# A change to a kernel

A Trainium2 kernel in raw Bass. Each change is traced through the code before it is run; then its result is given, and at the end why.

## The inputs

From the reference program:

~~~python
D_MODEL = 1024
BATCH = 1
SEQ = 1024
DEPTH = 1
CHUNK = 64
GDN_HEADS = 4
GDN_HEAD_DIM = 128
GDN_WIDTH = GDN_HEADS * GDN_HEAD_DIM
GDN_CONV = 4
SWA_HEADS = 8
SWA_KV_HEADS = 2
SWA_HEAD_DIM = 64
SWA_WIDTH = SWA_HEADS * SWA_HEAD_DIM
SWA_KV_WIDTH = SWA_KV_HEADS * SWA_HEAD_DIM
SWA_WINDOW = 128
SWA_WIN_CHUNKS = SWA_WINDOW // CHUNK
MIX_WIDTH = GDN_WIDTH + SWA_WIDTH
IN_SIZES = (3 * GDN_WIDTH, GDN_WIDTH, GDN_HEADS, GDN_HEADS, SWA_WIDTH, SWA_KV_WIDTH, SWA_KV_WIDTH)
IN_WIDTH = 4 * GDN_WIDTH + 2 * GDN_HEADS + SWA_WIDTH + 2 * SWA_KV_WIDTH
PEER_HEADS = 8
PEER_N_KEYS = 128
PEER_N_EXPERTS = PEER_N_KEYS * PEER_N_KEYS
PEER_QUERY_DIM = 256
PEER_HALF = PEER_QUERY_DIM // 2
PEER_TOPK = 16
PEER_TOKEN_BLOCK = 128
DEEPNORM_ALPHA = (2.0 * DEPTH) ** 0.25
DEEPNORM_BETA = (8.0 * DEPTH) ** -0.25
LN_EPS = 1e-5
RMS_EPS = 1e-6
L2_EPS = 1e-6
kernel_name = 'hybrid_gdn_swa_sink_peer_deepnorm'
_drawn_inputs = setup_inputs
def setup_inputs(seed: int = 0) -> dict:
    key = jax.random.key(seed)
    ks = jax.random.split(key, 18)
    f32 = jnp.float32
    L = DEPTH
    nrm = lambda k, shape, s: jax.random.normal(k, shape, f32) * s
    x = jax.random.normal(ks[0], (BATCH, SEQ, D_MODEL), f32)
    w_in = nrm(ks[1], (L, D_MODEL, IN_WIDTH), D_MODEL ** -0.5)
    gdn_conv_w = nrm(ks[2], (L, GDN_CONV, 3 * GDN_WIDTH), GDN_CONV ** -0.5)
    gdn_a_log = jnp.log(jax.random.uniform(ks[3], (L, GDN_HEADS), f32, 1.0, 16.0))
    dt = jnp.exp(jax.random.uniform(ks[4], (L, GDN_HEADS), f32, math.log(1e-3), math.log(1e-1)))
    gdn_dt_bias = dt + jnp.log(-jnp.expm1(-dt))
    gdn_norm_w = 1.0 + nrm(ks[5], (L, GDN_HEAD_DIM), 0.02)
    swa_sinks = nrm(ks[6], (L, SWA_HEADS), 0.5)
    w_out = nrm(ks[7], (L, MIX_WIDTH, D_MODEL), DEEPNORM_BETA * MIX_WIDTH ** -0.5)
    ln1_g = 1.0 + nrm(ks[8], (L, D_MODEL), 0.02)
    ln1_b = nrm(ks[9], (L, D_MODEL), 0.02)
    peer_wq = nrm(ks[10], (L, D_MODEL, PEER_HEADS * PEER_QUERY_DIM), D_MODEL ** -0.5)
    peer_k1 = nrm(ks[11], (L, PEER_HEADS, PEER_N_KEYS, PEER_HALF), PEER_HALF ** -0.5)
    peer_k2 = nrm(ks[12], (L, PEER_HEADS, PEER_N_KEYS, PEER_HALF), PEER_HALF ** -0.5)
    peer_u = nrm(ks[13], (L, PEER_N_EXPERTS, D_MODEL), D_MODEL ** -0.5)
    peer_v = nrm(ks[14], (L, PEER_N_EXPERTS, D_MODEL), DEEPNORM_BETA)
    ln2_g = 1.0 + nrm(ks[15], (L, D_MODEL), 0.02)
    ln2_b = nrm(ks[16], (L, D_MODEL), 0.02)
    return {'x': x, 'w_in': w_in, 'gdn_conv_w': gdn_conv_w, 'gdn_a_log': gdn_a_log,
            'gdn_dt_bias': gdn_dt_bias, 'gdn_norm_w': gdn_norm_w, 'swa_sinks': swa_sinks,
            'w_out': w_out, 'ln1_g': ln1_g, 'ln1_b': ln1_b, 'peer_wq': peer_wq,
            'peer_k1': peer_k1, 'peer_k2': peer_k2, 'peer_u': peer_u, 'peer_v': peer_v,
            'ln2_g': ln2_g, 'ln2_b': ln2_b}
def setup_inputs(seed=0):
    import zlib
    import numpy as np
    out = dict(_drawn_inputs(seed))
    spreads = {}
    factors = {'gdn_norm_w': 3.111, 'swa_sinks': 8.0, 'ln2_g': 2.864, 'ln2_b': 2.858}
    for name, (base, spread) in spreads.items():
        noise = np.random.default_rng([zlib.crc32(name.encode()), seed]).standard_normal(out[name].shape)
        drawn = base * np.exp(spread * noise) if base else spread * noise
        out[name] = __import__('jax').numpy.asarray(drawn.astype(out[name].dtype))
    for name, factor in factors.items():
        out[name] = (out[name] * factor).astype(out[name].dtype)
    return out
~~~

## The kernel

This version passes the check below. Parts that the changes do not touch are left out, as marked.

~~~python
from collections import namedtuple
from contextlib import ExitStack, contextmanager
import concourse.bass as bass
import numpy as np
from concourse import mybir
F32 = mybir.dt.float32
F32R = mybir.dt.float32r
BF16 = mybir.dt.bfloat16
U32 = mybir.dt.uint32
ALU = mybir.AluOpType
ACT = mybir.ActivationFunctionType
AX = mybir.AxisListType.X
P = 128
T = 1024
D = 1024
NT = T // P
KC = D // P
# ... lines 18 to 22 left out
PH = 8
TOPK = 16
NK = 128
HALF = 512
TG = 64
ALPHA = 2.0 ** 0.25
LN_EPS = 1e-5
RMS_EPS = 1e-6
L2_EPS = 1e-6
MASKED = -1e30
REPLACED = -3e38
TAIL = 4
AHEAD_R = PH + TAIL
NS = 4
TS = NS * P
TD = T - TS
ND = TD // P
AHEAD_G = TD // TG
# ... lines 41 to 47 stand in the diff
C_IOTA = C_N
C_TRIU = C_IOTA + 128
C_NEG, C_ONES, C_UNIT, C_LEVEL = C_TRIU + 128, C_TRIU + 256, C_TRIU + 384, C_TRIU + 448
C_ALL = C_LEVEL + (LEVELS - 1) * 64
def constants():
    c = np.zeros((P, C_ALL), np.float32)
    i, j = np.arange(P)[:, None], np.arange(P)[None, :]
    c[:, C_ID:C_ID + 128] = i == j
    c[:, C_TRIU:C_TRIU + 128] = i <= j
    c[:, C_NEG:C_NEG + 128] = np.where(j >= i, 0.0, MASKED)
    c[:, C_ONES:C_ONES + 128] = 1.0
    c[:, C_ONE] = 1.0
    c[:, C_UNIT:C_UNIT + 64] = i % 64 == j[:, 0:64]
    for n in range(LEVELS - 1):
        bi, bj = (i % 64) >> n, j[:, 0:64] >> n
        c[:, C_LEVEL + 64 * n:C_LEVEL + 64 * (n + 1)] = np.where((bi % 2 == 1) & (bj == bi - 1), -1.0, 0.0)
    c[:, C_IOTA:C_IOTA + 128] = j
    c[:, C_IOTA16:C_IOTA16 + 16] = np.arange(16)
    c[:, C_EPS + 0] = LN_EPS
    c[:, C_EPS + 1] = RMS_EPS
    c[:, C_EPS + 2] = L2_EPS
    c[:, C_EPS + 3] = L2_EPS * P
    return c
def window_masks():
    q = np.arange(P)[:, None] // 64
    k = np.arange(2 * P)[None, :] // 64
    m = np.where((k == q + 1) | (k == q + 2), 0.0, MASKED).astype(np.float32)
    out = np.stack([m] * NT)
    out[0, :, :P] = MASKED
# ... lines 77 to 82 stand in the diff
Engines = namedtuple("Engines", "sync tensor scalar vector gpsimd")
Mixer = namedtuple("Mixer", "sync sync_last tensor_first tensor scalar_first scalar vector gpsimd turn x1_high x1_low "
                            "last_root last_norm last_affine over wq_in x_lo x1_done x1_out tick")
Front = namedtuple("Front", "sync tensor tensor_last scalar scalar_last vector gpsimd stored tok_stored pad_stored mm evac exps lengths_in silu")
@contextmanager
def stage_semaphores(nc):
    used = {}
    def sem(name):
        handle = nc.alloc_semaphore(name)
        used[handle.num] = handle
        return handle
    yield sem
    nc.clear_and_free_semaphores(list(used.values()))
    nc.all_engine_barrier()
def project(nc, sem, io, scr, ba, small, cst, mats, sides, psum, x1s, x1d, hold, ids, w0, first_in):
    with ExitStack() as ctx:
        def sb(name, shape, dt=F32):
            return ctx.enter_context(nc.sbuf_tensor(name, shape, dt))
# ... lines 101 to 252 left out
        def channels_plain(act, b):
# ... lines 254 to 256 left out
            nc.scalar.activation(out[s][:], ps[s].rearrange("p h t -> p (h t)"), ACT.Copy).then_inc(evac[s], 1)
            if b + 2 < N_BLK:
                split_w(act, n + 1, s, order_of(b) + 1)
        def split_w(act, n, s, done):
            act.wait_ge(w_in[s], 16 * (n + 1))
            act.wait_ge(mm[s], done)
            nc.scalar.activation(wh[s][:], wr[s][:], ACT.Copy).then_inc(w_hi[s], 1)
        def scalar(act):
            act.wait_ge(zeroed, 4)
            def split_part(q, dst):
                act.wait_ge(part_in[q % 2], 16 * (q // 2 + 1))
                nc.scalar.activation(dst, part[q % 2][:, 0:dst.shape[-1]], ACT.Copy).then_inc(part_hi, 1)
# ... lines 269 to 273 left out
            def channels(i, s):
                act.wait_ge(mm[s], i + 1)
                act.wait_ge(conv_done[s], i)
                nc.scalar.activation(raw[s][:, 3:3 + T], ps[s].rearrange("p h t -> p (h t)"),
                                     ACT.Copy).then_inc(evac[s], 1)
# ... lines 279 to 292 left out
            for t in range(NT):
# ... lines 294 to 300 left out
                nc.scalar.activation(svt[s][:], ps[s][:, 1, z1:z1 + P], ACT.Copy)
                nc.scalar.activation(ba[:, t, :], ps[s][:, 1, z1 + P:TOK // 2], ACT.Copy).then_inc(evac[s], 1)
# ... lines 303 to 317 left out
            nc.scalar.activation(rowT[:], psum[0:NT * 2 * GH, 5, 0:P], ACT.Copy).then_inc(prep["rowT"], 1)
# ... lines 319 to 434 left out
def mix_tokens(nc, sem, io, scr, small, cst, mats, sides, psum, x1s, x1d, hold, ids, w0, first_in, front, front_sems):
    with ExitStack() as ctx:
        def sb(name, shape, dt=F32):
            return ctx.enter_context(nc.sbuf_tensor(name, shape, dt))
# ... lines 439 to 447 left out
        lng = sb("m_lng", [P, D])
        lnb = sb("m_lnb", [P, D])
# ... lines 450 to 456 left out
        xt = [hold[:, 6, :], sb("m_xt1", [P, D])]
# ... lines 458 to 491 left out
        ln_in = sem("ln_in")
# ... lines 493 to 513 left out
        def load(sp, c, s, first=0):
# ... lines 515 to 529 left out
        def store(sp, c, s, more=True):
# ... lines 531 to 534 left out
        def sync(sp):
# ... lines 536 to 554 left out
            sp.dma_start(lng[:], io["ln1_g"].partition_broadcast(P)).then_inc(ln_in, 16)
            sp.dma_start(lnb[:], io["ln1_b"].partition_broadcast(P)).then_inc(ln_in, 16)
# ... lines 557 to 753 left out
        def turn(pe, t):
# ... lines 755 to 761 left out
            elif TURNED[t] == 3:
# ... lines 763 to 780 left out
        def scalar(act):
# ... lines 782 to 788 left out
            def scale_probs(c, half):
                act.wait_ge(S["rec"], 2 * c + half + 1)
                for a in range(4 * half, 4 * half + 4):
                    last = nc.scalar.activation(sc[:, a, :], sc[:, a, :], ACT.Copy, scale=mx[:, 3, a:a + 1])
                last.then_inc(S["p_nrm"], 1)
            def evacuate_probs(c, half):
                act.wait_ge(S["p_tr"], 2 * c + half + 1)
                nc.scalar.activation(pT[:, 4 * half:4 * half + 4].rearrange("p a k q -> p (a k q)"), ATT,
                                     ACT.Copy).then_inc(S["p_ev"], 1)
            def begin_u(d):
                act.wait_ge(S["t1T"], d + 1)
                nc.scalar.activation(tu[:, 1], begin_bank(d), ACT.Copy).then_inc(S["u1"], 1)
            def split_wout(k):
                act.wait_ge(wout_in[k % 2], 16 * (k // 2 + 1))
                nc.scalar.activation(wout[0][:, k, :], wout_raw[k % 2][:], ACT.Copy).then_inc(wout_hi, 1)
            def body(c, i, s, before, after):
# ... lines 805 to 824 left out
                nc.scalar.activation(uu[:], bank(1), ACT.Copy).then_inc(S["u_ev"], 1)
# ... lines 826 to 837 left out
                nc.scalar.activation(mixT[s][0][:, GH:, :], bank(4), ACT.Copy).then_inc(S["ma"], 1)
                act.wait_ge(S["ogT"], now)
                nc.scalar.activation(mixT[s][0][:, 0:GH, :], bank(1), ACT.Copy).then_inc(S["mg"], 1)
            begin_u(0)
            tiles(body)
        def x1_high(act, t):
# ... lines 844 to 846 left out
            nc.scalar.activation(x1_part(t, 0), x_ps[TURNED[t]], ACT.Copy).then_inc(x_hi, 1)
# ... lines 848 to 868 left out
        def vector(dve):
# ... lines 870 to 927 left out
            def body(c, i, s, before, after):
# ... lines 929 to 934 left out
                for n in range(LV):
# ... lines 936 to 956 left out
                    elif n == LV - 2:
# ... lines 958 to 1027 left out
        def gpsimd(pool):
            pool.wait_ge(ln_in, 32)
# ... lines 1030 to 1039 left out
def retrieve(nc, sem, io, scr, cst, psum, x1s, x1d, hold, w0, key1, key2, gate, mixer):
    with ExitStack() as ctx:
        def sb(name, shape, dt=F32):
            return ctx.enter_context(nc.sbuf_tensor(name, shape, dt))
        kk = [sb(f"r_kk{s}", [P, NK]) for s in range(2)]
# ... lines 1045 to 1058 left out
        ur = sb("r_ur", [P, KC, P])
        uh = [sb("r_uh0", [P, KC, P], F32R), uh1]
        rest = sb("r_rest", [P, NT, NK])
        top = [sb(f"r_top{s}", [P, NT, TOPK]) for s in range(2)]
        sc = [sb(f"r_sc{s}", [P, NT, NK]) for s in range(2)]
# ... lines 1064 to 1082 left out
        u_in, u_hi, u_lo = sem("r_u_in"), sem("r_u_hi"), sem("r_u_lo")
        h_mm = [sem(f"r_h_mm{n}") for n in range(2)]
        gelu = [sem(f"r_gelu{n}") for n in range(2)]
        h_out = [sem(f"r_h_out{n}") for n in range(2)]
        q_first, qe_first, s_first, se_first = ([sem(f"r_first_{n}{s}") for s in range(2)] for n in "q qe s se".split())
        kk_in = [sem(f"r_kk{s}") for s in range(2)]
        half_done = [sem(f"r_half{s}") for s in range(2)]
        searching, mi1 = sem("r_search_step"), sem("r_index1")
        turned2 = sem("r_top2_in_psum")
        c_new, sorting = sem("r_cand_new"), sem("r_cand_sort_step")
        g_sub, g_exp, g_step, g_out = (sem(f"r_gate_{n}") for n in "sub exp step out".split())
        p_step = sem("r_pos_step")
        p_ready = [sem(f"r_pos_ready{v}") for v in range(2)]
        pool_step = sem("r_pick_step")
        last_step = [sem(f"r_last_step{s}") for s in range(2)]
        p_square = sem("r_pick_square")
        p_diff = [sem(f"r_pick_diff{s}") for s in range(2)]
        p_match = [sem(f"r_pick_match{s}") for s in range(2)]
        picked_all = [sem(f"r_picked{v}") for v in range(2)]
# ... lines 1102 to 1108 stand in the diff
            def head(h):
                for s in range(2):
                    sp.wait_ge(w_lo[s], h)
                    sp.dma_start(wr[s][:], io["wq"][2 * h + s]).then_inc(w_in[s], 16)
                load_u(h)
                for s in range(2):
                    sp.wait_ge(s_mm[s], h)
                    sp.dma_start(kk[s][:], io["keysT"][2 * h + s]).then_inc(kk_in[s], 16)
            sp.wait_ge(mixer.over, NT)
            load_u(0)
            for s in range(2):
                sp.dma_start(kk[s][:], io["keysT"][s]).then_inc(kk_in[s], 16)
            mixer.sync_last(sp)
            for h in range(1, PH):
                head(h)
                store_hidden(h - 1)
            load_u(PH)
            store_hidden(PH - 1)
            for b in range(PH + 1, AHEAD_R):
                load_u(b)
                if b > PH + 1:
                    store_hidden(b - 2)
            for b in range(AHEAD_R - 2, AHEAD_R):
                store_hidden(b)
            for n in range(2):
                sp.wait_ge(h_out[n], 16 * AHEAD_R // 2)
            sp.wait_ge(mixer.x1_out, 16 * NT)
        def tensor(pe):
# ... lines 1137 to 1210 left out
            for b in range(PH, AHEAD_R):
                for part in range(2):
                    hidden(b, part)
        def scalar(act):
            def weights(h, sides=(0, 1)):
                for s in sides:
                    act.wait_ge(w_in[s], 16 * h)
                    act.wait_ge(q_mm[s], h)
                    nc.scalar.activation(wh[s][:], wr[s][:], ACT.Copy).then_inc(w_hi[s], 1)
            def split_u(b, v):
                act.wait_ge(u_in, 16 * (b + 1))
                act.wait_ge(h_mm[v], b // 2)
                nc.scalar.activation(uh[v][:], ur[:], ACT.Copy).then_inc(u_hi, 1)
# ... lines 1224 to 1228 left out
            def scores(h, v, more=True):
                for s in range(2):
                    act.wait_ge(q_mm[s], h + 1)
                    act.wait_ge(s_mm[s], h)
                    nc.scalar.activation(qT[s][:], q_ps[s].rearrange("p b t -> p (b t)"), ACT.Copy).then_inc(q_ev[s], 1)
# ... lines 1234 to 1236 left out
                for s in range(2):
# ... lines 1238 to 1241 left out
                    nc.scalar.activation(sc[s].rearrange("p t n -> p (t n)"),
                                         s_ps.rearrange("p b n -> p (b n)"), ACT.Copy).then_inc(s_ev[s], 1)
# ... lines 1244 to 1253 left out
            for s in range(2):
                act.wait_ge(mixer.wq_in[s], 16)
                nc.scalar.activation(wh[s][:], wr[s][:], ACT.Copy).then_inc(w_hi[s], 1)
            split_u(0, 0)
            def query_half(s, n):
                act.wait_ge(q_mm[s] if n else q_first[s], 1)
                nc.scalar.activation(qT[s][:, n * HALF:(n + 1) * HALF], q_ps[s][:, n, :],
                                     ACT.Copy).then_inc(q_ev[s] if n else qe_first[s], 1)
            def scores_half(s, n):
                act.wait_ge(s_mm[s] if n else s_first[s], 1)
                nc.scalar.activation(sc[s][:, 4 * n:4 * n + 4, :].rearrange("p t n -> p (t n)"), s_ps[:, n, :],
                                     ACT.Copy).then_inc(s_ev[s] if n else se_first[s], 1)
# ... lines 1266 to 1303 left out
        def vector(dve):
            def split_u(b, v):
                dve.wait_ge(u_hi, b + 1)
                nc.vector.tensor_tensor(ul[v][:], ur[:], uh[v][:].bitcast(F32), ALU.subtract).then_inc(u_lo, 1)
# ... lines 1308 to 1332 left out
            def head(i, v, more=True):
# ... lines 1334 to 1344 left out
                for s in range(2):
# ... lines 1346 to 1349 left out
                    if n == 2 * PH - 1:
                        split_u(AHEAD_R - 2, 0)
# ... lines 1352 to 1375 left out
                if not more:
                    split_u(AHEAD_R - 1, 1)
# ... lines 1378 to 1440 left out
        def gpsimd(pool):
# ... lines 1442 to 1445 left out
            def split_u(b, v):
                pool.wait_ge(u_hi, b + 1)
                nc.gpsimd.tensor_tensor(ul[v][:], ur[:], uh[v][:].bitcast(F32), ALU.subtract).then_inc(u_lo, 1)
# ... lines 1449 to 1484 left out
def build_gates(nc, sem, io, scr, cst, psum, key1, key2, gate, x1d, hold, pickT, id_u, id_v, hs, v_landed):
    with ExitStack() as ctx:
        def sb(name, shape, dt=F32):
            return ctx.enter_context(nc.sbuf_tensor(name, shape, dt))
# ... lines 1489 to 1495 left out
        one1 = [sb(f"g_one{s}", [P, R, NK]) for s in range(2)]
        one2 = [sb(f"g_two{s}", [P, R, NK]) for s in range(2)]
        gt = [sb(f"g_tile{s}", [P, NK, TG]) for s in range(2)]
        iota = sb("g_iota", [P, NK])[:, :]
        iota_in = sem("g_iota_in")
        ur = sb("g_ur", [P, KC, P])
# ... lines 1502 to 1504 left out
        u_in, u_hi, u_lo = sem("g_u_in"), sem("g_u_hi"), sem("g_u_lo")
# ... lines 1506 to 1521 left out
        with nc.Block() as block:
            @block.tensor
            def _(pe):
# ... lines 1525 to 1535 left out
                for q in range(STEPS):
# ... lines 1537 to 1542 left out
                    for n in range(R):
                        if n % 4 == 0:
                            pe.wait_ge(evac[n // 4], q)
                        last = nc.tensor.matmul(psum[:, n // 4, (n % 4) * NK:(n % 4 + 1) * NK],
# ... lines 1547 to 1563 left out
            def _(dve):
                def split_u(b):
                    dve.wait_ge(u_hi, b + 1)
                    nc.vector.tensor_tensor(ul[:], ur[:], uh[:].bitcast(F32), ALU.subtract).then_inc(u_lo, 1)
# ... lines 1568 to 1576 left out
                nc.vector.scalar_tensor_tensor(idf[:], key1[:, 0:NS, :], float(NK), key2[:, 0:NS, :],
# ... lines 1578 to 1583 left out
                for q in range(STEPS):
# ... lines 1585 to 1594 left out
                    nc.vector.tensor_tensor(one1[s][:], iota.unsqueeze(1).broadcast_to([P, R, NK]),
                                            pickT[:, 0, q * R:(q + 1) * R].unsqueeze(2).broadcast_to([P, R, NK]),
# ... lines 1597 to 1625 left out
            def _(act):
                def pick_rows(t):
                    act.wait_ge(tr, t + 1)
                    nc.scalar.activation(pickT[:, 3, t * P:(t + 1) * P], psum[:, 5 + 2 * (t % 2), 2 * P:3 * P], ACT.Copy, scale=-1.0)
                    nc.scalar.activation(pickT[:, 0:3, t * P:(t + 1) * P],
                                         psum[:, 5 + 2 * (t % 2), 0:3 * P].rearrange("p (n t) -> p n t", n=3),
                                         ACT.Copy).then_inc(tr_ev, 1)
# ... lines 1633 to 1654 left out
                for b in range(TD // TG):
                    act.wait_ge(u_in, 16 * (b + 1))
                    act.wait_ge(h_mm, b)
                    nc.scalar.activation(uh[:], ur[:], ACT.Copy).then_inc(u_hi, 1)
                    act.wait_ge(stored[b % 2], 16 * (b // 2))
                    for r in range(PER):
                        q = PER * b + r
                        for n in range(4):
                            act.wait_ge(mm[q % 2], (q // 2) * 4 + n + 1)
                            nc.scalar.activation(gt[b % 2][:, :, r * R + 4 * n:r * R + 4 * n + 4].rearrange("p k t -> p t k"),
                                                 psum[:, n, :].rearrange("p (t k) -> p t k", t=4),
                                                 ACT.Copy).then_inc(evac[n], 1)
                        if q + 2 < STEPS:
                            hot(q + 2)
                    act.wait_ge(h_mm, b + 1)
                    act.wait_ge(h_out[b % 2], 16 * (b // 2))
                    nc.scalar.activation(act_out[b % 2][:], psum[:, 6 + b % 2, :], ACT.Gelu).then_inc(gelu, 1)
            def store(sp, b):
                sp.wait_ge(evac[3], (b + 1) * PER)
                sp.dma_start(scr["G"][:, :, b].rearrange("g p j t -> p g (j t)"),
                             gt[b % 2].rearrange("p (g j) t -> p g (j t)", j=2)).then_inc(stored[b % 2], 16)
                sp.wait_ge(gelu, b + 1)
                sp.dma_start(scr["hidden"][AHEAD_R + b], act_out[b % 2][:]).then_inc(h_out[b % 2], 16)
            @block.sync
            def _(sp):
                sp.dma_start(iota, io["consts"][:, C_IOTA:C_IOTA + NK]).then_inc(iota_in, 16)
# ... lines 1681 to 1687 stand in the diff
                        for t in range(1, NS):
                            sp.dma_start(xs[:, t, :], scr["x1"][t * P:(t + 1) * P, :]).then_inc(x_in[1], 16)
                    if b:
                        store(sp, b - 1)
                store(sp, TD // TG - 1)
                sp.wait_ge(x_in[1], 16 * (NS - 1))
                for n in range(2):
                    sp.wait_ge(stored[n], 16 * (TD // TG // 2))
                    sp.wait_ge(h_out[n], 16 * (TD // TG // 2))
def spread(first, last, count, slots):
    table = {}
    for n in range(count):
        at = first + n * (last - first) / count
        g = int(at)
        table.setdefault((g, int((at - g) * slots)), []).append(n)
    return table
def experts(nc, sem, io, scr, cst, psum, x1d, hold, id_u, id_v, gate_s, hs, v_landed, out):
    with ExitStack() as ctx:
        def sb(name, shape, dt=F32):
            return ctx.enter_context(nc.sbuf_tensor(name, shape, dt))
        NG = NK // 2
        SHORT = AHEAD // 2
        Q = 2 * ND
        U_SLOTS, V_SLOTS = 8, 4
        xs = hold[:, 0:NS, :]
# ... lines 1713 to 1724 stand in the diff
        av = [sb(f"e_a{j}", [P, TD]) for j in range(2)]
        aT = sb("e_aT", [P, P])
        column = sb("e_column", [P, 32 * (4 * Z_RING + 1)])
        centres = column[:, 31:31 + 128 * Z_RING].rearrange("p (m w) -> p m w", w=32)
        st = sb("f_st", [P, NT, 2, 6])
        mv = sb("f_mv", [P, NT, 2])
        root = sb("f_root", [P, NT])
# ... lines 1732 to 1740 stand in the diff
        v_hi = [sem(f"v_hi{j}") for j in range(2)]
        v_lo = [sem(f"v_lo{j}") for j in range(2)]
        h_mm = [sem(f"h_mm{j}") for j in range(2)]
        gelu = [sem(f"gelu{j}") for j in range(2)]
        a_mul = [sem(f"a_mul{j}") for j in range(2)]
        a_hi = [sem(f"a_hi{j}") for j in range(2)]
        a_lo = [sem(f"a_lo{j}") for j in range(2)]
        y_mm = sem("y_mm")
        y_add = [sem(f"y_add{b}") for b in range(4)]
        y_last = sem("y_last")
        x1_in = sem("x1_in")
        u_landed = [sem(f"u_row_landed{n}") for n in range(U_RING)]
        s_landed = [sem(f"last_row_landed{n}") for n in range(U_RING - 1 + V_RING)]
        dotted = sem("u_row_dotted")
        weighted = sem("v_rows_weighted")
        scaled, summed = sem("last_rows_scaled"), sem("last_row_summed")
        cleared, centred = sem("column_cleared"), sem("column_centred")
        s_gelu, s_gated, s_turned, s_ready, s_added = (sem(f"s_{n}") for n in "gelu gated turned ready added".split())
# ... lines 1759 to 1762 left out
        KEEP = PHASE[NS - 1]
# ... lines 1764 to 1766 left out
            return (2, 6, 3, 7, 2, 4, 3, 5)[q]
        dots = {}
        for s in range(NS - 1):
            done_by = PHASE[s + 1] - (1.0 if s < NS - 2 else 0.25)
            for at, ks in spread(max(PHASE[s] - 1.0, 0.0), done_by, P, U_SLOTS).items():
                dots[at] = [P * s + k for k in ks]
        steps = {}
        for s in range(NS - 1):
            for at, ns in spread(PHASE[s] + 0.5, PHASE[s + 1] - 0.1, 32, V_SLOTS).items():
                steps[at] = [32 * s + n for n in ns]
        STEPS = 32 * (NS - 1)
        sums = spread(PHASE[NS - 1] + 0.25, PHASE[NS], P, U_SLOTS)
        sum_ring = u_ring[1:] + v_ring
        S_RING = len(sum_ring)
        totals = (xs[:, NS - 1, :], u_ring[0][:])
        steps_of = {g: [n for c in range(V_SLOTS) for n in steps.get((g, c), [])] for g in range(NG)}
        def rows_of(t):
            return xs[:, t, :] if t < NS else y[:, t - NS, :]
# ... lines 1785 to 1818 stand in the diff
                for j, src in enumerate(("ln2_g", "ln2_b")):
                    sp.wait_ge(u_lo[j], NG - SHORT)
                    sp.dma_start(ur[j].rearrange("p k e -> p (k e)"), io[src].partition_broadcast(P)).then_inc(u_in[j], 16)
                for t in range(NT):
                    if t < NT - 2:
                        sp.wait_ge(done, t + 1)
                    else:
                        sp.wait_ge(done_last, t - NT + 3)
                    sp.dma_start(out[0, t * P:(t + 1) * P, :], rows_of(t)).then_inc(stored, 16)
                sp.wait_ge(stored, 16 * NT)
            @block.gpsimd
            def _(pool):
                def gather_u(n):
                    s, k = 1 + n // P, n % P
                    if n >= U_RING:
                        pool.wait_ge(dotted, n - U_RING + 1)
                    pool.indirect_dma_start(out=u_ring[n % U_RING][:], out_offset=None, in_=io["u"],
                                            in_offset=bass.IndirectOffsetOnAxis(ap=id_u[:, s, k:k + 1], axis=0)
# ... lines 1837 to 1845 left out
                def gather_last(n):
                    if n >= S_RING:
                        pool.wait_ge(summed, n - S_RING + 1)
                    elif n < U_RING - 1:
# ... lines 1850 to 1860 left out
                order += [(u_at[P * (NS - 1) - U_RING + n + 1], PHASE[NS - 1], 2, n, 0) for n in range(U_RING - 1)]
                for _, _, side, n, j in sorted(order):
                    if side == 0:
                        gather_u(n)
                    elif side == 1:
# ... lines 1866 to 1870 left out
                for t in range(NT - 2):
                    if t == 0:
                        pool.wait_ge(u_in[1], ln_in)
# ... lines 1874 to 1876 left out
            def _(pe):
                def hidden(g, j):
                    pe.wait_ge(u_hi[j], g - SHORT + 1)
                    pe.wait_ge(u_lo[j], g - SHORT + 1)
                    pe.wait_ge(gelu[j], g - SHORT)
# ... lines 1882 to 1887 left out
                def values(g, q0, q1):
                    s = g % 2
                    if q0 == 0:
                        for j in range(2):
                            pe.wait_ge(v_hi[j], g + 1)
                            pe.wait_ge(v_lo[j], g + 1)
                            pe.wait_ge(a_hi[j], g + 1)
                            pe.wait_ge(a_lo[j], g + 1)
                    for q in range(q0, q1):
# ... lines 1897 to 1900 left out
                        elif q % 2 == 0 and g == NG - 1 and q >= 4:
                            pe.wait_ge(y_last, q - 3)
                        elif q % 2 == 0:
                            pe.wait_ge(y_add[q // 2 % 2], 2 * g + q // 4)
                        else:
                            first, final = g == KEEP, g == NG - 1
                            if first and q // 2 < 2:
                                pe.wait_ge(s_added, 2 * (NS - 1))
                            elif first:
# ... lines 1910 to 1913 left out
                        for j in range(2):
                            nc.tensor.matmul(acc, ah[s][j][:, r], vh[s][j][:, c], start=(first and j == 0), stop=False)
                            nc.tensor.matmul(acc, ah[s][j][:, r], vl[s][j][:, c], start=False, stop=False)
                            last = nc.tensor.matmul(acc, al[s][j][:, r], vh[s][j][:, c], start=False,
                                                    stop=(final and j == 1))
                        last.then_inc(y_mm, 1)
# ... lines 1920 to 1928 left out
                                                    column[:, 32 * (4 * (n % Z_RING) + j) + 31 - i:32 * (4 * (n % Z_RING) + j) + 63 - i],
                                                    v_ring[(4 * n + j) % V_RING][:, c * HALF:(c + 1) * HALF],
                                                    start=(i == 0), stop=(i == 31), tile_position=(0, 32 * j))
                    last.then_inc(weighted, 1)
                def turn(s):
                    pe.wait_ge(s_gated, s + 1)
                    pe.wait_ge(s_added, 2 * s)
                    nc.tensor.transpose(psum[:, 6, 0:P], hs[:, s, :], cst[:, C_ID:C_ID + P]).then_inc(s_turned, 1)
                for g in range(NG + 1):
                    for c in range(V_SLOTS):
                        if c < 2 and SHORT <= g < NG:
                            hidden(g, c)
                        if c == 0 and g in PHASE[:NS - 1]:
                            turn(PHASE.index(g))
                        if c >= 2 and g >= 1:
                            values(g - 1, ND * (c - 2), ND * (c - 1))
                        for n in steps.get((g, c), []):
                            weigh_rows(n)
# ... lines 1947 to 1960 stand in the diff
                        act.wait_ge(y_mm, Q * (g - 1))
                    nc.scalar.activation(ah[g % 2][j][:], av[j][:], ACT.Copy).then_inc(a_hi[j], 1)
                def activate(g, j):
                    act.wait_ge(h_mm[j], g - SHORT + 1)
                    act.wait_ge(a_lo[j], g)
                    nc.scalar.activation(av[j][:], psum[:, j, :], ACT.Gelu).then_inc(gelu[j], 1)
                def centre(n):
                    if n >= Z_RING:
                        act.wait_ge(weighted, n - Z_RING + 1)
                    nc.scalar.activation(centres[:, 4 * (n % Z_RING):4 * (n % Z_RING) + 4, 0], aT.rearrange("p (j i) -> p j i", j=4)[:, :, n % 32],
                                         ACT.Copy).then_inc(centred, 1)
                def root_of(t):
                    act.wait_ge(aggr, t + 1)
                    nc.scalar.activation(root[:, t:t + 1], mv[:, t, 1:2], ACT.Sqrt,
                                         bias=cst[:, C_EPS:C_EPS + 1]).then_inc(rooted, 1)
                def normalize(t):
                    act.wait_ge(shifted, t + 1)
                    nc.scalar.activation(rows_of(t), rows_of(t), ACT.Identity, scale=rstd[:, t:t + 1],
                                         bias=shift[:, t:t + 1]).then_inc(nrm, 1)
                act.wait_ge(cleared, 1)
                for g in range(NG):
                    starts = PHASE.index(g) if g in PHASE else None
                    if starts is not None:
                        act.wait_ge(dotted, P * starts)
                        nc.scalar.activation(hs[:, starts, :], hs[:, starts, :], ACT.Gelu).then_inc(s_gelu, 1)
                    else:
                        for n in steps_of[g]:
                            centre(n)
                    for j in range(2):
                        if g >= SHORT:
                            activate(g, j)
                        split_a(g, j)
                        if SHORT <= g + 1 < NG:
                            split_u(g + 1, j)
                        if j == 0 and starts is not None and starts < NS - 1:
                            act.wait_ge(s_turned, starts + 1)
                            nc.scalar.activation(aT[:], psum[:, 6, 0:P], ACT.Copy).then_inc(s_ready, 1)
# ... lines 1998 to 2003 stand in the diff
                    if g - 4 in PHASE[1:NS]:
                        normalize(PHASE.index(g - 4) - 1)
                root_of(NS - 1)
                for t in range(NS - 1, NT):
                    if t + 1 < NT:
                        root_of(t + 1)
                    if t < NT - 2:
                        normalize(t)
            @block.vector
            def _(dve):
                def split_u(g, j):
                    dve.wait_ge(u_hi[j], g - SHORT + 1)
# ... lines 2016 to 2022 stand in the diff
                    if g < SHORT:
                        dve.wait_ge(u_in[j], 16 * (g + 1))
                        dve.wait_ge(a_lo[j], g)
                        src = ur[j].rearrange("p k e -> p (k e)")[:, 0:TD]
                    else:
                        dve.wait_ge(gelu[j], g - SHORT + 1)
                        src = av[j][:]
                    nc.vector.tensor_tensor(av[j].rearrange("p (b t) -> p b t", t=TG), src.rearrange("p (b t) -> p b t", t=TG),
                                            gt[:, :, j, :], ALU.mult).then_inc(a_mul[j], 1)
                def split_a(g, j):
                    dve.wait_ge(a_hi[j], g + 1)
                    nc.vector.tensor_tensor(al[g % 2][j][:], av[j][:], ah[g % 2][j][:].bitcast(F32),
                                            ALU.subtract).then_inc(a_lo[j], 1)
                def gather(g, q0, q1):
                    for q in range(q0, q1):
                        if KEEP <= g < NG - 1 and q % 2:
                            continue
                        t, n = divmod(q, 2)
                        c = slice(n * HALF, (n + 1) * HALF)
                        dve.wait_ge(y_mm, Q * g + q + 1)
# ... lines 2043 to 2048 left out
                        add.then_inc(y_last if g == NG - 1 else y_add[q % 4 if g < KEEP else q // 2 % 2], 1)
# ... lines 2050 to 2086 left out
                def weight(t):
                    dve.wait_ge(nrm, t + 1)
                    dve.wait_ge(u_in[0], ln_in)
# ... lines 2090 to 2094 left out
                def scale_last(t):
# ... lines 2096 to 2099 left out
                    dve.wait_ge(u_in[1], ln_in)
                    nc.vector.scalar_tensor_tensor(rows_of(t), rows_of(t), rstd[:, t:t + 1], lnb,
                                                   ALU.mult, ALU.add).then_inc(done_last, 1)
                nc.vector.memset(column[:], 0.0).then_inc(cleared, 1)
                for g in range(NG):
                    if g in PHASE[:NS]:
                        s = PHASE.index(g)
                        if s:
                            add_rows(s - 1)
                        dve.wait_ge(s_gelu, s + 1)
                        nc.vector.tensor_tensor(hs[:, s, :], hs[:, s, :], gate_s[:, s, :], ALU.mult).then_inc(s_gated, 1)
                        if s == NS - 1:
                            nc.vector.tensor_scalar(totals[0], totals[0], ALPHA, None, ALU.mult)
                            nc.vector.memset(totals[1], 0.0).then_inc(scaled, 1)
                            dve.wait_ge(s_gated, NS)
                            dve.wait_ge(scaled, 1)
                    dot_rows(g, 0)
                    dot_rows(g, 1)
                    weigh(g, 0)
                    dot_rows(g, 2)
                    split_a(g, 0)
# ... lines 2121 to 2127 stand in the diff
                    if g:
                        gather(g - 1, 0, 2)
                    dot_rows(g, 5)
                    if SHORT <= g + 1 < NG:
                        split_u(g + 1, 1)
                    if g:
                        gather(g - 1, 2, 4)
                    dot_rows(g, 6)
# ... lines 2136 to 2141 stand in the diff
                    if g - 1 in PHASE[1:NS]:
                        statistics(PHASE.index(g - 1) - 1)
                    if g - 3 in PHASE[1:NS]:
                        shift_of(PHASE.index(g - 3) - 1)
                dve.wait_ge(summed, P)
                for n in range(2):
                    c = slice(n * HALF, (n + 1) * HALF)
                    nc.vector.tensor_tensor(totals[0][:, c], totals[0][:, c], totals[1][:, c], ALU.add).then_inc(s_added, 1)
                for t in range(NS - 1):
                    weight(t)
                for t in range(NS - 1, NT):
                    if t >= NS:
                        gather(NG - 1, 2 * (t - NS), 2 * (t - NS) + 2)
                    statistics(t)
                    if NS <= t < NT - 1:
                        shift_of(t - 1)
                    if t >= NS + 1:
                        weight(t - 2)
# ... lines 2160 to 2164 left out
def build(nc, io, out):
    with ExitStack() as ctx:
        def sb(scope, name, shape, dt=F32):
            return scope.enter_context(nc.sbuf_tensor(name, shape, dt))
        scr = {
# ... lines 2170 to 2174 left out
            "x1": nc.dram_tensor("s_x1", (T, D), F32).ap(),
            "hidden": nc.dram_tensor("s_hidden", (AHEAD, P, TD), F32).ap(),
            "G": nc.dram_tensor("s_G", (NK // 2, P, TD // TG, 2, TG), F32).ap(),
        }
        psum = ctx.enter_context(nc.psum_tensor("psum", [P, 8, HALF], F32))
        cst = sb(ctx, "cst", [P, C_N])
        cst_in = ctx.enter_context(nc.semaphore("cst_in"))
# ... lines 2182 to 2192 left out
        hold = sb(ctx, "hold", [P, NS + V_RING, D])
# ... lines 2194 to 2196 left out
        with ExitStack() as sparse:
# ... lines 2198 to 2200 left out
            with stage_semaphores(nc) as sem:
                with ExitStack() as early:
# ... lines 2203 to 2257 left out
def layout(inputs):
    a = {k: np.asarray(v) for k, v in inputs.items()}
    def blocks(w):
        return np.ascontiguousarray(w.reshape(KC, P, -1, P).transpose(2, 1, 0, 3))
    def rows(w):
        return np.ascontiguousarray(w.reshape(KC, P, -1).transpose(1, 0, 2))
    w = a["w_in"][0]
    q0 = 4 * GH * P + 2 * GH
    k0, v0 = q0 + AH * AD, q0 + AH * AD + 2 * AD
    order = np.concatenate([np.arange(AD) + (r * 4 + p) * AD for p in range(4) for r in range(2)])
    pairs = np.concatenate([np.arange(AD) + h * AD for p in range(4) for h in (p, p + 4)])
    w_out = np.concatenate([a["w_out"][0][0:GH * P], a["w_out"][0][GH * P:][pairs]])
    sinks = a["swa_sinks"][0][[4 * r + 2 * half + m for half in range(2) for r in range(2) for m in range(2)]]
    channels = np.concatenate([w[:, 0:3 * GH * P], w[:, q0 + order], w[:, k0:v0]], axis=1)
    keys = np.stack([a["peer_k1"][0], a["peer_k2"][0]], axis=1).transpose(0, 1, 3, 2).reshape(2 * PH, P, NK)
    return {
        "x": a["x"][0], "xT": np.ascontiguousarray(a["x"][0].T), "w_ch": blocks(channels),
        "w_tok": rows(np.concatenate([w[:, 3 * GH * P:4 * GH * P], w[:, v0:], w[:, 4 * GH * P:q0]], axis=1)),
        "conv_w": np.ascontiguousarray(a["gdn_conv_w"][0].reshape(4, N_CONV, P).transpose(2, 1, 0)),
# ... lines 2277 to 2284 stand in the diff
    import concourse.bacc as bacc
    from concourse.bass_utils import run_bass_kernel_spmd
    nc = bacc.Bacc("TRN2", target_bir_lowering=False, num_devices=1)
    arrays = {f"in_{k}": v for k, v in layout(inputs).items()}
    io = {k[3:]: nc.dram_tensor(k, v.shape, mybir.dt.from_np(v.dtype), kind="ExternalInput").ap()
          for k, v in arrays.items()}
    out = nc.dram_tensor("out", (1, T, D), F32, kind="ExternalOutput").ap()
    build(nc, io, out)
    result = run_bass_kernel_spmd(nc, [arrays], core_ids=[0])
    return result.results[0]["out"]
~~~

## The check

Each version is built for the chip and then run in the instruction-level simulator with its race detector on. The run must end, and the outputs must be finite and agree with the reference within bounds. A version can fail by a data race, a semaphore race, a deadlock, NaN or inf, wrong values, a read of memory that it has not written, or a refusal by the build. The simulator fills memory that was never written with NaN and refuses most reads of bytes that still belong to an earlier tile.

## Change 1, to the kernel above

~~~diff
--- before.py
+++ after.py
@@ -41,7 +41,7 @@
 U_RING, V_RING, Z_RING = 4, 8, 4
 WIDE, NARROW = 4, 4
 CAND = WIDE * TOPK + (TOPK - WIDE) * NARROW
-PHASE = (0, 18, 36, 53, 64)
+PHASE = (0, 19, 36, 53, 64)
 AHEAD = AHEAD_R + AHEAD_G
 LEVELS = 7
 C_ID, C_IOTA16, C_EPS, C_ONE, C_N = 0, 128, 144, 148, 149
@@ -77,6 +77,8 @@
     return out
 def ts(start, size):
     return bass.ds(start, size)
+def u_block(io, b):
+    return io["uT"][b // 2][:, b % 2]
 def wait_apart(engine, tick, semaphore, value):
     engine.wait_ge(semaphore, value)
     engine.sem_inc(tick, 1)
@@ -1102,7 +1104,7 @@
         def sync(sp):
             def load_u(b):
                 sp.wait_ge(u_lo, b)
-                sp.dma_start(ur[:], io["uT"][b]).then_inc(u_in, 16)
+                sp.dma_start(ur[:], u_block(io, b)).then_inc(u_in, 16)
             def store_hidden(b):
                 sp.wait_ge(gelu[b % 2], b // 2 + 1)
                 sp.dma_start(scr["hidden"][b], act_out[b % 2][:]).then_inc(h_out[b % 2], 16)
@@ -1681,7 +1683,7 @@
                 sp.dma_start(xs[:, 0, :], scr["x1"][0:P, :]).then_inc(x_in[0], 16)
                 for b in range(TD // TG):
                     sp.wait_ge(u_lo, b)
-                    sp.dma_start(ur[:], io["uT"][AHEAD_R + b]).then_inc(u_in, 16)
+                    sp.dma_start(ur[:], u_block(io, AHEAD_R + b)).then_inc(u_in, 16)
                     if b == 1:
                         sp.wait_ge(numbered, 1)
                         sp.wait_ge(tr, ND)
@@ -1713,12 +1715,15 @@
         v_ring = [hold[:, NS + n, :] for n in range(V_RING)]
         u_ring = [sb(f"e_u_row{n}", [P, D]) for n in range(U_RING)]
         y = sb("e_y", [P, ND, D])
-        ur = [sb(f"e_ur{j}", [P, KC, P]) for j in range(2)]
-        vr = sb("e_vr", [P, D])
+        u_raw = sb("e_ur", [P, 2, KC, P])
+        ur = [u_raw[:, j] for j in range(2)]
         uh = [sb(f"e_uh{j}", [P, KC, P], F32R) for j in range(2)]
         ul = [sb(f"e_ul{j}", [P, KC, P], F32R) for j in range(2)]
         vh = [[sb(f"e_vh{s}{j}", [P, D], F32R) for j in range(2)] for s in range(2)]
-        vl = [[sb(f"e_vl{s}{j}", [P, D], F32R) for j in range(2)] for s in range(2)]
+        with ExitStack() as below:
+            v_raw = [below.enter_context(nc.sbuf_tensor(f"e_vr{s}", [P, 2, D], F32)) for s in range(2)]
+        v_low = [sb(f"e_vl{s}", [P, 2, D], F32R) for s in range(2)]
+        vl = [[v_low[s][:, j, :] for j in range(2)] for s in range(2)]
         ah = [[sb(f"e_ah{s}{j}", [P, TD], F32R) for j in range(2)] for s in range(2)]
         al = [[sb(f"e_al{s}{j}", [P, TD], F32R) for j in range(2)] for s in range(2)]
         gt = sb("e_g", [P, TD // TG, 2, TG])
@@ -1732,9 +1737,10 @@
         rstd = sb("f_rstd", [P, NT])
         shift = sb("f_shift", [P, NT])
         lng, lnb = (ur[j].rearrange("p k e -> p (k e)") for j in range(2))
-        ln_in = 16 * (NG + 1)
+        ln_in = 16 * (SHORT + 1)
         u_in = [sem(f"u_in{j}") for j in range(2)]
-        v_in = [sem(f"v_in{j}") for j in range(2)]
+        pair_in = sem("u_pair_in")
+        v_in = sem("v_in")
         g_in = sem("g_in")
         u_hi = [sem(f"u_hi{j}") for j in range(2)]
         u_lo = [sem(f"u_lo{j}") for j in range(2)]
@@ -1785,34 +1791,34 @@
         with nc.Block() as block:
             @block.sync
             def _(sp):
-                def load_u(g, j):
-                    if g < SHORT:
+                def load_activated(g):
+                    for j in range(2):
                         sp.wait_ge(a_mul[j], g)
                         sp.dma_start(ur[j].rearrange("p k e -> p (k e)")[:, 0:TD],
                                      scr["hidden"][2 * g + j]).then_inc(u_in[j], 16)
-                    else:
+                def load_u(g):
+                    for j in range(2):
                         sp.wait_ge(a_mul[j], SHORT)
                         sp.wait_ge(u_lo[j], g - SHORT)
-                        sp.dma_start(ur[j][:], io["uT"][2 * g + j]).then_inc(u_in[j], 16)
+                    sp.dma_start(u_raw[:], io["uT"][g]).then_inc(pair_in, 16)
                 def load_gates(g):
                     for j in range(2):
                         sp.wait_ge(a_mul[j], g)
                     sp.dma_start(gt[:], scr["G"][g]).then_inc(g_in, 16)
-                def load_v(g, j):
-                    sp.wait_ge(v_lo[1 - j], g + j)
-                    sp.dma_start(vr[:], io["v"][(2 * g + j) * NK:(2 * g + j + 1) * NK, :]).then_inc(v_in[j], 16)
-                for j in range(2):
-                    load_u(0, j)
+                def load_v(g):
+                    if g >= 2:
+                        sp.wait_ge(y_mm, Q * (g - 1))
+                    sp.dma_start(v_raw[g % 2][:], io["v2"][g]).then_inc(v_in, 16)
+                load_activated(0)
                 for g in range(NG):
                     if SHORT < g + 1 < NG:
-                        for j in range(2):
-                            load_u(g + 1, j)
+                        load_u(g + 1)
                     load_gates(g)
-                    load_v(g, 0)
-                    if g + 1 <= SHORT:
-                        for j in range(2):
-                            load_u(g + 1, j)
-                    load_v(g, 1)
+                    load_v(g)
+                    if g + 1 < SHORT:
+                        load_activated(g + 1)
+                    elif g + 1 == SHORT:
+                        load_u(g + 1)
                     if g == 0:
                         for t in range(ND):
                             sp.dma_start(y[:, t, :], scr["x1"][TS + t * P:TS + (t + 1) * P, :]).then_inc(x1_in, 16)
@@ -1947,14 +1953,14 @@
             @block.scalar
             def _(act):
                 def split_u(g, j):
-                    act.wait_ge(u_in[j], 16 * (g + 1))
+                    act.wait_ge(pair_in, 16 * (g - SHORT + 1))
                     act.wait_ge(h_mm[j], g - SHORT)
                     nc.scalar.activation(uh[j][:], ur[j][:], ACT.Copy).then_inc(u_hi[j], 1)
                 def split_v(g, j):
-                    act.wait_ge(v_in[j], 16 * (g + 1))
+                    act.wait_ge(v_in, 16 * (g + 1))
                     if g >= 2:
                         act.wait_ge(y_mm, Q * (g - 1))
-                    nc.scalar.activation(vh[g % 2][j][:], vr[:], ACT.Copy).then_inc(v_hi[j], 1)
+                    nc.scalar.activation(vh[g % 2][j][:], v_raw[g % 2][:, j, :], ACT.Copy).then_inc(v_hi[j], 1)
                 def split_a(g, j):
                     act.wait_ge(a_mul[j], g + 1)
                     if g >= 2:
@@ -1998,6 +2004,7 @@
                             act.wait_ge(s_ready, starts + 1)
                             for n in steps_of[g]:
                                 centre(n)
+                    for j in range(2):
                         split_v(g, j)
                     if g - 2 in PHASE[1:NS]:
                         root_of(PHASE.index(g - 2) - 1)
@@ -2016,7 +2023,7 @@
                     nc.vector.tensor_tensor(ul[j][:], ur[j][:], uh[j][:].bitcast(F32), ALU.subtract).then_inc(u_lo[j], 1)
                 def split_v(g, j):
                     dve.wait_ge(v_hi[j], g + 1)
-                    nc.vector.tensor_tensor(vl[g % 2][j][:], vr[:], vh[g % 2][j][:].bitcast(F32),
+                    nc.vector.tensor_tensor(vl[g % 2][j], v_raw[g % 2][:, j, :], vh[g % 2][j][:].bitcast(F32),
                                             ALU.subtract).then_inc(v_lo[j], 1)
                 def weigh(g, j):
                     dve.wait_ge(g_in, 16 * (g + 1))
@@ -2121,7 +2128,6 @@
                     if SHORT <= g + 1 < NG:
                         split_u(g + 1, 0)
                     dot_rows(g, 3)
-                    split_v(g, 0)
                     weigh(g, 1)
                     dot_rows(g, 4)
                     split_a(g, 1)
@@ -2136,6 +2142,7 @@
                     if g:
                         gather(g - 1, 4, 6)
                     dot_rows(g, 7)
+                    split_v(g, 0)
                     if g:
                         gather(g - 1, 6, Q)
                     split_v(g, 1)
@@ -2277,8 +2284,9 @@
         "a_log": a["gdn_a_log"][0], "dt_bias": a["gdn_dt_bias"][0], "norm_w": a["gdn_norm_w"][0],
         "sinks": sinks, "w_out": w_out, "ln1_g": a["ln1_g"][0], "ln1_b": a["ln1_b"][0],
         "wq": blocks(a["peer_wq"][0]), "keysT": np.ascontiguousarray(keys),
-        "uT": np.ascontiguousarray(a["peer_u"][0].reshape(NK, NK, KC, P).transpose(0, 3, 2, 1)),
-        "u": a["peer_u"][0], "v": a["peer_v"][0], "ln2_g": a["ln2_g"][0], "ln2_b": a["ln2_b"][0],
+        "uT": np.ascontiguousarray(a["peer_u"][0].reshape(NK // 2, 2, NK, KC, P).transpose(0, 4, 1, 3, 2)),
+        "u": a["peer_u"][0], "v": a["peer_v"][0],
+        "v2": np.ascontiguousarray(a["peer_v"][0].reshape(NK // 2, 2, NK, D).transpose(0, 2, 1, 3)), "ln2_g": a["ln2_g"][0], "ln2_b": a["ln2_b"][0],
         "consts": constants(), "wmask": window_masks(),
     }
 def kernel(**inputs):
~~~

### Trace

1. The hunks, in order.
 - `PHASE` becomes `(0, 19, 36, 53, 64)`, which moves the spread of dot and weigh rows.
 - `u_block(io, b)` reads `io["uT"][b // 2][:, b % 2]`.
 - The two early users of `uT` (`retrieve`, `build_gates`) call it.
 - In `experts`, `ur[0]` and `ur[1]` become views of `u_raw` `[P, 2, KC, P]`. `vr` becomes `v_raw[0..1]`, allocated in a closed `ExitStack`, and `v_low[0..1]` follow with the views `vl`.
 - `ln_in` becomes `16 * (SHORT + 1)`; `pair_in` is new; `v_in` becomes one semaphore.
 - Sync: `load_activated(g)`, `load_u(g)` for a pair, `load_v(g)` for a pair, and a new issue order.
 - Scalar: `split_u` waits on `pair_in`, `split_v` reads `v_raw[g % 2][:, j, :]`, and both `split_v` calls come after the j loop.
 - Vector: `split_v` writes `vl` from `v_raw`; `split_v(g, 0)` moves behind `dot_rows(g, 7)`.
 - Host: `uT` is regrouped in pairs, and `v2` is added.

2. Constants. `AHEAD_R = PH + TAIL` = 12. `TD` = 1024 - 512 = 512, so `AHEAD_G` = 8. `AHEAD` = 20, `SHORT` = 10, `NG` = 64, `ND` = 4 and `Q` = 8.

3. Host layouts. The reshape of `uT` is (pair, 2, key, KC, P), and the transpose (0, 4, 1, 3, 2) gives (pair, P, 2, KC, key). `[b // 2][:, b % 2]` is then `[P, KC, key]`, the old block b. `v2` is (pair, key, 2, D), so `[:, j, :]` of pair g holds rows `(2g+j)*NK` onward. Both are right.

4. Space. Per partition, the old code holds `ur` 8 KiB, `vr` 4 KiB and `vl` 16 KiB. The new code holds `u_raw` 8 KiB, and `v_raw` and `v_low` over one another at 16 KiB. The total shrinks by 4 KiB.

5. Is the overlay of `v_raw` and `v_low` sound? The stack is released, then two tensors of the same sizes are taken, so `v_low[s]` lies on `v_raw[s]` if the allocation is stack-like. Vector reads `v_raw[g % 2][:, j, :]` and writes the same bytes, element on element, with the same step. `tensor_tensor` has no 2-port mode, per the Trainium skill's VectorE page, so the halves are not split over two ports. The Scalar read is ordered by `dve.wait_ge(v_hi[j], g + 1)`. Half j=1 is not touched by the write of half j=0.

6. Is the overwrite by the next load ordered? `load_v(g)` for g >= 2 waits `y_mm >= Q*(g-1)`. At g=2 that is 8, the end of `values(0)`, which waited on both `v_lo` and `v_hi` of group 0. Slot 0 has no reader left. At g=63 the value is 496, the end of `values(61)`. The bytes close.

7. Can other increments meet the wait on `v_in`? `load_v(0)` and `load_v(1)` both add 16. Between them, Sync waits only for `a_mul[j] >= 1`. `weigh(0, 1)` increments `a_mul[1]` without needing any `v_in`, and Scalar reaches `act.wait_ge(v_in, 16)` only after `split_a(0, 1)`, which itself waits for `a_mul[1] >= 1`. So `load_v(1)` may be issued while `load_v(0)` is in flight and before that wait has passed. The Trainium skill's DMA page warns that two DMAs in flight on one semaphore can fill each other's count, and calls for one semaphore per slot. At g=2, `y_mm >= 8` shows only that group 0 was consumed, so the wait for 32 is exposed likewise. This is a semaphore race by the rule; in time the first load has a long head start.

8. `u_in` and `ln_in`. `load_activated` runs for g = 0..9, ten increments of 16 per side. The later affine load adds the eleventh, so `16 * (SHORT + 1)` = 176 is right.

9. `pair_in`. `load_u(10)` is issued at Sync trip 9 by the `elif`, and `load_u(11)` at trip 10 by `SHORT < g + 1`. `split_u(g, j)` wants `16 * (g - 10 + 1)`, 16 for g=10. `load_u(11)` waits for both `u_lo >= 1`, after both Scalar waits have passed. This counter is clean.

10. Does the first pair load get issued? `load_u(10)` runs, for j in 0 and 1, `sp.wait_ge(a_mul[j], SHORT)` and `sp.wait_ge(u_lo[j], 0)`, then issues one DMA. It therefore needs `a_mul[0] >= 10` and `a_mul[1] >= 10`. `a_mul[1]` reaches 10 only at `weigh(9, 1)`, its tenth increment.

11. Vector order at trip g=9: `weigh(g, 0)`, `dot_rows(g, 2)`, `split_a(g, 0)`, then `if SHORT <= g + 1 < NG: split_u(g + 1, 0)`, then `dot_rows(g, 3)` and `weigh(g, 1)`. The condition is 10 <= 10 < 64, true. `split_u(10, 0)` begins with `dve.wait_ge(u_hi[0], 1)`.

12. Who raises `u_hi[0]` to 1? Only Scalar's `split_u(10, 0)`, in trip 9 after `split_a(9, 0)`, and it first does `act.wait_ge(pair_in, 16)`. `pair_in` has one writer, the pair DMA of `load_u`, and its first issue is `load_u(10)`, held by `a_mul[1] >= 10`. The cycle is: Sync waits for Vector's `weigh(9, 1)`; Vector sits in front of it at `u_hi[0] >= 1`; Scalar waits for `pair_in`; `pair_in` waits for Sync.

13. Could anything break the cycle? Sync at trip 9 has already gone through `load_gates(9)` and `load_v(9)`, whose `y_mm >= 64` is met by `values(7)` on Tensor trip 8. No earlier trip calls `load_u`, since trips 0 to 8 have g + 1 < 10 and take `load_activated`. Vector executes its queue in order. The old code waited on `a_mul[j]` for its own side alone, and `weigh(9, 0)` does stand before `split_u(10, 0)`, so side 0 could go. Merging the sides added the wait on side 1. The cycle holds on every schedule.

14. Remaining places. From trip 10 on the order would have worked: `load_u(11)` needs `u_lo[1] >= 1`, given by `split_u(10, 1)` in trip 9. The later `split_v` calls precede `values(g)` on Tensor's next trip. With `PHASE` at 19, `starts` is found by `PHASE.index`, and the step tables are derived from it.

15. Two faults stand. The cycle at group 9 is certain and independent of timing: no output can be completed. The shared `v_in` is an earlier exposure but depends on two loads overlapping, or on the detector judging two DMAs of one queue as unordered. The forecast is a hang at the change from stored activations to pair loads, with a semaphore race report as the rival.

Verdict before the run: it deadlocks (chance of passing: 3 in 100).

### Result

The version failed with a semaphore race.

~~~text
SemaphoreRace: SP (I-12336) increments semaphore 148:v_in from 16 to 32 and is not ordered after Activation (I-24778)'s wait for it >= 16, which can be met by SP (I-12324) (incremented it to 16) and also by this update: on hardware the wait may pass after either.
~~~

## Trying a fix

Step 7 found the reported race: `load_v(1)` raises `v_in` from 16 to 32 unordered after Scalar's wait for 16, which `load_v(0)` should meet alone. Each slot needs its own count. Steps 10 to 12's cycle also needs `weigh(g, 1)` before `split_u(g + 1, 0)`.

~~~diff
--- before.py
+++ after.py
@@ -1741,5 +1741,5 @@
         u_in = [sem(f"u_in{j}") for j in range(2)]
         pair_in = sem("u_pair_in")
-        v_in = sem("v_in")
+        v_in = [sem(f"v_in{s}") for s in range(2)]
         g_in = sem("g_in")
         u_hi = [sem(f"u_hi{j}") for j in range(2)]
@@ -1809,5 +1809,5 @@
                     if g >= 2:
                         sp.wait_ge(y_mm, Q * (g - 1))
-                    sp.dma_start(v_raw[g % 2][:], io["v2"][g]).then_inc(v_in, 16)
+                    sp.dma_start(v_raw[g % 2][:], io["v2"][g]).then_inc(v_in[g % 2], 16)
                 load_activated(0)
                 for g in range(NG):
@@ -1958,5 +1958,5 @@
                     nc.scalar.activation(uh[j][:], ur[j][:], ACT.Copy).then_inc(u_hi[j], 1)
                 def split_v(g, j):
-                    act.wait_ge(v_in, 16 * (g + 1))
+                    act.wait_ge(v_in[g % 2], 16 * (g // 2 + 1))
                     if g >= 2:
                         act.wait_ge(y_mm, Q * (g - 1))
@@ -2126,8 +2126,8 @@
                     dot_rows(g, 2)
                     split_a(g, 0)
+                    dot_rows(g, 3)
+                    weigh(g, 1)
                     if SHORT <= g + 1 < NG:
                         split_u(g + 1, 0)
-                    dot_rows(g, 3)
-                    weigh(g, 1)
                     dot_rows(g, 4)
                     split_a(g, 1)
~~~

`load_v(g + 2)` waits for `values(g)`, which follows both `v_hi` waits of group g, so each slot's next increment is ordered after Scalar's waits. At trip 9 `weigh(9, 1)` needs nothing from the pair load, so `a_mul[1]` reaches 10 and the load is issued. One semaphore is added. The overlay of `v_raw` and `v_low`, and rows moved by `PHASE` in partly unprinted code, remain the risks; a pass is likelier than not. Chance of passing: 77 in 100.

The patched version passed the check.

The pass confirms that the two edits together remove the report and let the program finish; the patched version was not run on a chip. Neither edit was tested alone, so the move of `split_u(g + 1, 0)` is not proven by a run. The patch cures the race. The move orders more than the cycle needs: trip 9 alone needs it, yet from trip 10 `split_u(g + 1, 0)` also stands behind the `gelu[1]` wait of `weigh(g, 1)`.

## Why change 1 failed

The deciding rule is that an increment which a wait did not count must be ordered after that wait, or after the increments that it counted; `load_v(1)` is ordered after neither. The Trainium skill's DMA page gives the reason: the second load's early engine completions can fill the count. A chip could thus split value rows that have not fully landed. This was not run.

Before the change, `sp.wait_ge(v_lo[1 - j], g + j)` and one `v_in` per side protected these lines: the next load on a side followed Vector's use of the other side.

For the cycle the rule is that an in-order queue must not hold, behind a wait, the instruction that this wait depends on. The old `load_u` waited for its own side's `a_mul[j]` alone, and `weigh(g, 0)` already stood in front of `split_u(g + 1, 0)`.

The trace in hindsight. Step 7 found the reported fault, with the right increments and missing order, then softened it with "in time the first load has a long head start". Step 15 went wrong: "depends on two loads overlapping". The checker asks whether the increment is ordered after the wait or after the increments that the wait counted, and step 7 had already shown that it is ordered after neither. Step 15 and the verdict then wrongly forecast the hang as the failure to be reported. That unordered pair is in groups 0 and 1, whereas the cycle of steps 10 to 13 begins at group 9, so the race had to be met first.

The cycle recounts correctly from the code, but the first run reported the race, so the hang itself was never seen. The patched version no longer contains it, because Vector reaches `weigh(9, 1)` before it waits on `u_hi[0]`. Its pass agrees with that reading without showing that the race repair alone would have hung.

To carry over. When several DMA loads raise one semaphore, check for each load which a wait of the consumer does not count that its issue is ordered after that wait, or after the completion of the loads which that wait counts. If it is not, rank that race by its first trip, ahead of a deadlock many trips later.
